# A change to a kernel

A Trainium2 kernel in raw Bass. Each change is traced through the code before it is run; then its result is given, and at the end why.

## The inputs

From the reference program:

~~~python
D_MODEL = 1024
BATCH = 1
SEQ = 256
DEPTH = 2
FOX_HEADS = 8
FOX_HEAD_DIM = 64
FOX_W = FOX_HEADS * FOX_HEAD_DIM
FORGET_BIAS_MEAN = 3.0
FORGET_W_SCALE = 0.1
RET_HEADS = 8
RET_QK_DIM = 64
RET_V_DIM = 128
RET_QK_W = RET_HEADS * RET_QK_DIM
RET_V_W = RET_HEADS * RET_V_DIM
RET_CHUNK = 128
MLA_HEADS = 8
MLA_Q_RANK = 384
MLA_KV_RANK = 256
MLA_NOPE_DIM = 64
MLA_ROPE_DIM = 32
MLA_V_DIM = 64
MLA_QK_DIM = MLA_NOPE_DIM + MLA_ROPE_DIM
MLA_V_W = MLA_HEADS * MLA_V_DIM
N_BRANCHES = 3
Q_BLOCK = 128
ROPE_THETA = 10000.0
RMS_EPS = 1e-6
D_FF = 3584
N_EXPERTS = 8
TOP_K = 2
N_DENSE = (DEPTH + 1) // 2
N_MOE = DEPTH // 2
IN_SPLITS = (FOX_W, FOX_W, FOX_W, FOX_HEADS,
             RET_QK_W, RET_QK_W, RET_V_W, RET_V_W,
             MLA_Q_RANK, MLA_KV_RANK, MLA_ROPE_DIM,
             N_BRANCHES * D_MODEL)
D_IN = 3 * FOX_W + FOX_HEADS + 2 * RET_QK_W + 2 * RET_V_W + MLA_Q_RANK + MLA_KV_RANK + MLA_ROPE_DIM + N_BRANCHES * D_MODEL
~~~

The reference program's inputs, by name, type and shape:

~~~text
x: float32 [1, 256, 1024]
norm_mix_w: float32 [2, 1024]
w_in: float32 [2, 1024, 8360]
fox_f_bias: float32 [2, 8]
ret_gn_w: float32 [2, 1024]
mla_q_norm_w: float32 [2, 384]
mla_kv_norm_w: float32 [2, 256]
mla_w_uq: float32 [2, 384, 768]
mla_w_uk: float32 [2, 256, 512]
mla_w_uv: float32 [2, 256, 512]
w_br_fox: float32 [2, 512, 1024]
w_br_ret: float32 [2, 1024, 1024]
w_br_mla: float32 [2, 512, 1024]
w_out: float32 [2, 1024, 1024]
norm_ffn_w: float32 [2, 1024]
dense_w_gate: float32 [1, 1024, 3584]
dense_w_up: float32 [1, 1024, 3584]
dense_w_down: float32 [1, 3584, 1024]
moe_w_router: float32 [1, 1024, 8]
moe_w_gate: float32 [1, 8, 1024, 3584]
moe_w_up: float32 [1, 8, 1024, 3584]
moe_w_down: float32 [1, 8, 3584, 1024]
final_norm_w: float32 [1024]
~~~

## The kernel

This version passes the check below. Parts that the changes do not touch are left out, as marked.

~~~python
from contextlib import ExitStack
import numpy as np
import concourse.bass as bass
from concourse import mybir
F32 = mybir.dt.float32
F32R = mybir.dt.float32r
I32 = mybir.dt.int32
ALU = mybir.AluOpType
ACT = mybir.ActivationFunctionType
AX = mybir.AxisListType
P = 128
D = 1024
SEQ = 256
# ... lines 14 to 16 left out
RET_K, RET_V = 64, 128
# ... lines 18 to 20 left out
D_FF = 3584
N_EXPERTS = 8
EPS = 1e-6
THETA = 10000.0
NB = SEQ // P
KC = D // P
# ... lines 27 to 35 left out
CONST_PARTS = dict(ident=P, causal=2 * P, cum=2 * P, decay=HEADS * 2 * P, ret_cos=NB * RET_K,
                   ret_sin=NB * RET_K, mla_cos=NB * ROPE, mla_sin=NB * ROPE, iota=P,
                   before=N_EXPERTS * N_EXPERTS)
# ... lines 39 to 45 left out
PARAM_AT = dict(mix=0, ffn=DEPTH * KC, gn=2 * DEPTH * KC, qn=3 * DEPTH * KC,
# ... lines 47 to 70 left out
MIX_RING = 4
FFN_RING = 6
PAIR_RING = 3
AHEAD = 2
FT = 512
N_FT = D_FF // FT
DENSE_STEP = 6
N_DENSE_TURNS = D_FF // 256 // 2
EXPERT_G = 6 * N_FT
# ... lines 80 to 88 left out
    def side(what, k=0):
# ... lines 90 to 157 left out
class Tiles:
    def __init__(self):
        self.number, self.act, self.dve = {}, [], []
        a = d = 0
        for layer in range(DEPTH):
            for step in PLAN:
                if step[0] == "turn" or (step[0] == "granule" and step[2] == 0):
                    self.number[layer, step[1]] = len(self.act)
                    by_act, by_dve = takers(step[1])
# ... lines 167 to 169 left out
TILES = Tiles()
# ... lines 171 to 181 left out
def right_in(step):
    if step[1] == "cumulate":
        yield "cumulate", 0
    elif step[1] == "softmax" and 1 <= step[2] < 17 or step[1] == "retention" and step[2]:
# ... lines 186 to 189 left out
def use_of_6(layer, what, k):
    return USE_OF_6[layer, what, k]
def use_of_7(layer, what, k):
    return USE_OF_7[layer, what, k]
def turn_count(layer, tile):
    return TURNS[layer, tile] + 1
# ... lines 196 to 204 stand in the diff
G_DENSE = MIX_G
G_MOE = G_MIX[1] + MIX_G
N_GRANULES = G_MOE + 2 * N_EXPERTS * EXPERT_G
class Stream:
    def __init__(self):
        self.slot, self.loads, self.before = [], [], []
        loads, last = [0] * FFN_RING, [None] * FFN_RING
        for g in range(N_GRANULES):
            if g < G_DENSE:
                s = g % MIX_RING
            elif g < G_MIX[1]:
# ... lines 216 to 225 left out
STREAM = Stream()
# ... lines 227 to 234 left out
EXPERT_ORDER = expert_order()
def build(nc, x, norm_mix_w, w_in, fox_f_bias, ret_gn_w, mla_q_norm_w, mla_kv_norm_w, mla_w_uq,
# ... lines 237 to 240 left out
    def sb(name, shape, dtype=F32):
        return ctx.enter_context(nc.sbuf_tensor(name, shape, dtype))
    def sem(name):
        return ctx.enter_context(nc.semaphore(name))
    with ctx:
        x_sb = sb("x_sb", [P, NB, D])
# ... lines 247 to 270 left out
        K = 1024
# ... lines 272 to 308 left out
        forget = sb("forget", [P, 4, NB, HEADS])
        bn = sb("bn", [P, HEADS, NB, 6])
        ret_stat = sb("ret_stat", [P, NB, HEADS, 2])
        ret_dev = sb("ret_dev", [P, NB, HEADS])
        prob_T = sb("prob_T", [P, 2, 384])
        raw_high = at("X", ARENA - 4 * GCOLS * 2, "raw_high", [P, FFN_RING - MIX_RING, GCOLS])
        d_silu = at("X", 0, "d_silu", [P, 2, 512])
        d_act = at("X", 4 * K, "d_act", [P, 2, 512])
        d_act_hi = at("X", 8 * K, "d_act_hi", [P, 2, 512], F32R)
        d_act_lo = at("X", 12 * K, "d_act_lo", [P, 2, 512], F32R)
# ... lines 319 to 325 stand in the diff
        xg_lo = at("X", 34 * K, "xg_lo", [P, KC, P], F32R)
        e_silu = at("X", 38 * K, "e_silu", [P, 2, FT])
        e_act = at("X", 42 * K, "e_act", [P, 2, FT])
        e_actT_hi = at("X", 46 * K, "e_actT_hi", [P, 2, 4, P], F32R)
        e_actT_lo = at("X", 50 * K, "e_actT_lo", [P, 2, 4, P], F32R)
        y_hi = at("X", 54 * K, "y_hi", [P, D], F32R)
        y_lo = at("X", 58 * K, "y_lo", [P, D], F32R)
        assert 62 * K <= ARENA - 4 * GCOLS * 2
        rt = at("X", 46 * K, "rt", [P, 6, NB, N_EXPERTS])
        pairs = at("X", 50 * K, "pairs", [P, 2, NB, N_EXPERTS, N_EXPERTS])
# ... lines 336 to 342 stand in the diff
            "consts_in", "small_in", "x_in", "rows_in", "final_in"))
        raw_in = [sem(f"raw_in{i}") for i in range(FFN_RING)]
        hi_split, lo_split = sem("hi_split"), sem("lo_split")
        granule_used = sem("granule_used")
        act_step, dve_step = sem("act_step"), sem("dve_step")
        params_turned, params_ready = sem("params_turned"), sem("params_ready")
        zeroed = sem("zeroed")
        router_hi_ready, router_lo_ready = sem("router_hi_ready"), sem("router_lo_ready")
        tile_act, tile_dve = sem("tile_act"), sem("tile_dve")
        turned_ready = sem("turned_ready")
        source_ready = sem("source_ready")
        deviation = sem("deviation")
        logits_abs, log_terms, forget_ready = sem("logits_abs"), sem("log_terms"), sem("forget_ready")
        scores_ready, scores_taken = sem("scores_ready"), sem("scores_taken")
# ... lines 357 to 371 stand in the diff
        stored = sem("stored")
        def const(name, *dims):
            v = cst[:, CONST_AT[name]:CONST_AT[name] + CONST_PARTS[name]]
            if len(dims) == 1:
                v = v.rearrange("p (a b) -> p a b", a=dims[0])
            return v
        ident = const("ident")
# ... lines 379 to 381 left out
        iota = const("iota")
        def channel_weights(what, layer, n):
            first = PARAM_AT[what] + layer * n
# ... lines 385 to 403 left out
            if tile.startswith("gate"):
# ... lines 405 to 413 left out
        GRANULE = {}
# ... lines 415 to 427 left out
        def expert_granule(p, e):
            what, i, half = EXPERT_ORDER[p]
            if what == "down":
                rows = slice(FT * i + 256 * half, FT * i + 256 * (half + 1))
                return 2, D, moe_w_down[0, e, rows, :].rearrange("(k p) c -> p k c", p=P)
            w = moe_w_gate if what == "gate" else moe_w_up
            return 4, FT, w[0, e, 512 * half:512 * (half + 1), FT * i:FT * (i + 1)].rearrange(
                "(k p) c -> p k c", p=P)
# ... lines 436 to 442 left out
        SOURCES = 8
# ... lines 444 to 459 left out
        def token_dst(tile, b):
            if tile == "ff":
                return forget[:, 0, b, :], HEADS
            if tile[:2] in ("uq", "rv"):
                n, buffer = int(tile[2]), mq[:, b].rearrange("p h d -> p (h d)") if tile[:2] == "uq" else rv[:, b]
                cols = 384 if tile[:2] == "uq" else 512
# ... lines 466 to 470 left out
        def turn_sources(tile):
# ... lines 472 to 474 left out
            else:
                if tile[:-1] in ("norm", "ffn", "oretT"):
                    src, first, n = (o_ret if tile[:-1] == "oretT" else normed), 4 * int(tile[-1]), 4
                elif tile[:-1] == "mergedT":
                    src, first, n = merged[int(tile[-1])], 0, 4
                else:
                    src, first, n = dict(cqT=(cq, 0, 3), ckvT=(ckvkr, 0, 2), rqT=(rq, 0, 4), rkT=(rk, 0, 4))[tile]
# ... lines 482 to 484 left out
        def turn_target(layer, tile):
# ... lines 486 to 492 left out
            first = 4 * int(tile[-1])
            weights = channel_weights(what, layer, KC)[first:first + 4] if what else None
            return hT_hi, hT_lo, weights, first, 4
        def plain_target(tile):
            if tile[:3] in ("mqT", "mkT"):
                first = 4 * int(tile[3])
# ... lines 499 to 502 left out
        def _(sp):
            sp.dma_start(cst[:], consts).then_inc(consts_in, 16)
            sp.dma_start(x_sb[:], x.rearrange("a (b p) d -> p (a b) d", p=P)).then_inc(x_in, 16)
            at_row = 0
            for w in (norm_mix_w, norm_ffn_w, ret_gn_w, mla_q_norm_w, mla_kv_norm_w):
                rows = w.rearrange("l (c p) -> (l c) p", p=P)
                n = rows.shape[0]
                sp.dma_start(params[at_row:at_row + n, :], rows).then_inc(small_in, 16)
                at_row += n
            sp.dma_start(forget_bias[:].rearrange("p l h -> p (l h)"),
                         fox_f_bias.rearrange("l h -> (l h)").partition_broadcast(P)).then_inc(small_in, 16)
            sp.dma_start(router_raw[:], moe_w_router[0].rearrange("(k p) e -> p k e", p=P)).then_inc(small_in, 16)
            def load(g, granule, loaded_before=None):
                s = STREAM.slot[g]
                n, cols, source = granule
                sp.dma_start(raw_slot(s)[:, 0:n * cols].rearrange("p (k c) -> p k c", k=n),
                             source).then_inc(raw_in[s], 16)
            def mixer(layer):
                for g in range(G_MIX[layer], G_MIX[layer] + MIX_G):
                    if STREAM.before[g] is not None:
                        sp.wait_ge(lo_split, STREAM.before[g] + 1)
                    load(g, GRANULE[g])
            mixer(0)
            for p in range(DENSE_STEP):
                if p < MIX_RING:
                    sp.wait_ge(lo_split, STREAM.before[G_DENSE + p] + 1)
                else:
                    sp.wait_ge(source_ready, SOURCES)
                load(G_DENSE + p, dense_granule(p, 0))
            with sp.Fori(1, N_DENSE_TURNS) as turn:
                for p in range(DENSE_STEP):
# ... lines 534 to 559 stand in the diff
            sp.dma_start(out.rearrange("a (b p) d -> p (a b) d", p=P), result[:]).then_inc(stored, 16)
            sp.wait_ge(stored, 16)
        @block.tensor
        def _(pe):
            mm = nc.tensor.matmul
            def three(dst, sides, moving, start, stop):
                mm(dst, sides[0], moving[0], start=start, stop=False)
                mm(dst, sides[0], moving[1], start=False, stop=False)
                return mm(dst, sides[1], moving[0], start=False, stop=stop)
            def split_arrived(g):
                pe.wait_ge(hi_split, g + 1)
                pe.wait_ge(lo_split, g + 1)
# ... lines 572 to 584 left out
            def granule(layer, g, tile, j, last):
                bank = 2 * (TILES.number[layer, tile] % 2)
                hi, lo, ready = operand(tile)
                n, cols, _ = GRANULE[g]
# ... lines 589 to 606 left out
                else:
                    for b in range(NB):
                        for k in range(n):
                            kk = 4 * j + k
# ... lines 611 to 613 left out
            def turn(layer, tile):
# ... lines 615 to 617 left out
                else:
                    pe.wait_ge(source_ready, SOURCES * layer + SOURCE_OF[tile])
                bank = 2 * (TILES.number[layer, tile] % 2)
# ... lines 621 to 685 left out
            def retention_values(layer, r):
# ... lines 687 to 694 left out
                mm(ps[:, 7, P:2 * P], pt[:, 2 * P:3 * P], rv[:, 1, vh], start=False, stop=True).then_inc(right_ready, 1)
            def side(layer, what, k):
                if what == "cumulate":
# ... lines 698 to 703 left out
                    mm(ps[:, 7, P:2 * P], log_f[:, 1], cum[:, 0:P], start=False, stop=True).then_inc(right_ready, 1)
# ... lines 705 to 728 left out
            nc.tensor.transpose(ps[:, 4, 0:N_PARAM], params[:], ident[0:N_PARAM, 0:N_PARAM]).then_inc(params_turned, 1)
# ... lines 730 to 735 left out
            with pe.Fori(0, N_DENSE_TURNS) as turn_no:
                g0 = turn_no * DENSE_STEP
                for p in range(DENSE_STEP):
                    g = G_DENSE + p
                    pe.wait_ge(hi_split, g0 + g + 1)
                    pe.wait_ge(lo_split, g0 + g + 1)
# ... lines 742 to 751 left out
                    else:
# ... lines 753 to 755 left out
                        for c in range(2):
                            for b in range(NB):
                                for n in range(2):
                                    tok = slice(SEQ * c + P * b, SEQ * c + P * (b + 1))
# ... lines 760 to 771 left out
            for b in range(NB):
                dst = ps[:, 4, N_EXPERTS * b:N_EXPERTS * (b + 1)]
                for k in range(KC):
                    tok = slice(P * b, P * (b + 1))
                    three(dst, (hT_hi[:, k, tok], hT_lo[:, k, tok]), (router_hi[:, k], router_lo[:, k]), k == 0, False)
                    i = mm(dst, hT_lo[:, k, tok], router_lo[:, k], start=False, stop=k == KC - 1)
            i.then_inc(logits_ready, 1)
            pe.wait_ge(chosen_ready, 1)
            chosen = [rt[:, CHOSEN, b] for b in range(NB)]
            own, whole = cum[:, 0:P], cum[:, P:2 * P]
            E8 = N_EXPERTS
            mm(ps[:, 5, 0:E8], own, chosen[0], start=True, stop=True)
            mm(ps[:, 5, E8:2 * E8], whole, chosen[0], start=True, stop=False)
# ... lines 785 to 832 stand in the diff
                                          (wh[:, c, cols], wl[:, c, cols]), i == 0 and f == 0,
                                          i == N_FT - 1 and f == 3)
                    else:
# ... lines 836 to 864 stand in the diff
            steps = [0]
            def then(i):
                steps[0] += 1
                i.then_inc(act_step, 1)
                act.wait_ge(act_step, steps[0])
            def split(g, turn=0, loads=0, used=0):
                s = STREAM.slot[g]
                act.wait_ge(raw_in[s], turn * (16 * loads) + 16 * STREAM.loads[g])
                if g >= PAIR_RING:
                    act.wait_ge(granule_used, turn * used + (g - PAIR_RING + 1))
                n = width(g)
                af(w_hi[:, g % PAIR_RING, 0:n], raw_slot(s)[:, 0:n], ACT.Copy).then_inc(hi_split, 1)
# ... lines 877 to 887 left out
            def take(layer, tile, g):
                bank = 2 * (TILES.number[layer, tile] % 2)
# ... lines 890 to 901 left out
                elif tile.startswith("gate"):
                    i = af(gates[gate_slot(tile)][:], ps[:, bank:bank + 2, :], ACT.Sigmoid)
                else:
                    dst, cols = token_dst(tile, 0)
                    i = af(dst, ps[:, bank, 0:cols], ACT.Copy)
                i.then_inc(tile_act, 1)
            def turned_tile(layer, tile):
                act.wait_ge(turned_ready, turn_count(layer, tile))
                bank = 2 * (TILES.number[layer, tile] % 2)
                hi, _, weights, first, n = turn_target(layer, tile)
# ... lines 912 to 922 left out
            def heads_split(layer, u):
                act.wait_ge(heads_ready, 4 * layer + u + 1)
                hi = ofoxT_hi if u < 2 else omlaT_hi
                af(hi[:, 2 * (u % 2):2 * (u % 2) + 2], ps[:, 4 + u % 2].rearrange("p (c t) -> p c t", c=2),
                   ACT.Copy).then_inc(heads_act, 1)
            def side(layer, what, k):
                if what in ("norm_mix", "norm_ffn"):
                    if what == "norm_mix" and layer == 0:
                        act.wait_ge(x_in, 16)
                    elif what == "norm_mix":
                        act.wait_ge(x_summed, 1)
# ... lines 934 to 936 left out
                elif what == "forget":
                    act.wait_ge(logits_abs, layer + 1)
                    then(af(forget[:, 2], forget[:, 1], ACT.Exp, scale=-1.0))
                    af(forget[:, 3], forget[:, 2], ACT.Ln, bias=1.0).then_inc(log_terms, 1)
# ... lines 941 to 947 left out
                elif what == "cumulate":
                    act.wait_ge(right_ready, use_of_7(layer, "cumulate", 0) + 1)
                    af(cum_T[:], ps[:, 7, 0:SEQ], ACT.Copy).then_inc(right_act, 1)
                elif what == "softmax":
                    if k < 16:
                        n = 16 * layer + k
                        act.wait_ge(row_max_ready, n + 1)
                        for b in range(NB):
                            cols = slice(P * b, P * b + P * (b + 1))
# ... lines 957 to 960 left out
                    if 1 <= k < 17:
                        act.wait_ge(right_ready, use_of_7(layer, "softmax", k - 1) + 1)
                        af(prob_T[:, (k - 1) % 2], ps[:, 7, 0:384], ACT.Copy).then_inc(right_act, 1)
                    if k >= 2 and (k - 2) % 4 == 3:
                        heads_split(layer, (k - 2) // 4)
                elif what == "retention" and k:
                    act.wait_ge(right_ready, use_of_7(layer, "retention", k - 1) + 1)
                    af(o_ret[:, :, RET_V * (k - 1):RET_V * k], ps[:, 7, 0:SEQ].rearrange("p (b e) -> p b e", b=NB),
                       ACT.Copy).then_inc(right_act, 1)
                elif what == "ret_norm":
                    act.wait_ge(ret_var_ready, HEADS * (layer + 1))
                    af(ret_dev[:], ret_stat[:, :, :, 1], ACT.Sqrt, bias=eps_col[:]).then_inc(ret_dev_ready, 1)
            def mixer(layer):
                g = G_MIX[layer]
                if layer == 0:
                    for first in range(AHEAD):
# ... lines 977 to 984 stand in the diff
                    elif step[0] == "turn":
                        turned_tile(layer, step[1])
                    else:
                        side(layer, *step[1:])
            act.wait_ge(zeroed, 1)
            act.wait_ge(small_in, 16 * 7)
            af(router_hi[:], router_raw[:], ACT.Copy).then_inc(router_hi_ready, 1)
            act.wait_ge(params_turned, 1)
            af(param_T[:], ps[:, 4, 0:N_PARAM], ACT.Copy).then_inc(params_ready, 1)
            act.wait_ge(params_ready, 1)
            mixer(0)
            with act.Fori(0, N_DENSE_TURNS) as turn_no:
                def silu(i):
                    act.wait_ge(granule_used, turn_no * DENSE_STEP + (G_DENSE + 2 * i + 1))
                    af(d_silu[:, i], ps[:, 2 * i, :], ACT.Silu).then_inc(d_silu_ready, 1)
                def hi_part(i):
                    act.wait_ge(d_act_ready, turn_no * 2 + (i + 3))
                    af(d_act_hi[:, i], d_act[:, i], ACT.Copy).then_inc(d_hi_ready, 1)
# ... lines 1003 to 1010 left out
                        hi_part(1)
            mixer(1)
            act.wait_ge(h_wide_ready, 1)
            af(h_hi[:], normed[:], ACT.Copy).then_inc(h_hi_ready, 1)
            act.wait_ge(logit_max_ready, 1)
# ... lines 1016 to 1052 stand in the diff
            last.then_inc(final_sq, 1)
            act.wait_ge(final_sq, 1)
            af(stat[:, 16:16 + NB], stat[:, 0:NB], ACT.Sqrt, bias=eps_col[:], scale=1.0 / D).then_inc(deviation, 1)
        @block.vector
        def _(dve):
            v = nc.vector
# ... lines 1059 to 1063 left out
            def split(g, turn=0, loads=0, used=0):
                s = STREAM.slot[g]
                dve.wait_ge(hi_split, turn * used + (g + 1))
                n = width(g)
                v.tensor_tensor(w_lo[:, g % PAIR_RING, 0:n], raw_slot(s)[:, 0:n],
                                w_hi.bitcast(F32)[:, g % PAIR_RING, 0:n], ALU.subtract).then_inc(lo_split, 1)
# ... lines 1070 to 1076 left out
            def take(layer, tile, g):
                bank = 2 * (TILES.number[layer, tile] % 2)
# ... lines 1079 to 1088 left out
                elif tile[:-1] in ("fox", "ret", "mla"):
                    branch, half = ("fox", "ret", "mla").index(tile[:-1]), int(tile[-1])
                    gate = f"gate{branch}{half}"
# ... lines 1092 to 1099 left out
                elif tile[:-1] == "out":
                    cols = slice(512 * int(tile[-1]), 512 * (int(tile[-1]) + 1))
                    i = v.tensor_tensor(x_sb[:, :, cols], x_sb[:, :, cols], ps[:, bank:bank + 2, :], ALU.add)
                else:
                    dst, cols = token_dst(tile, 1)
                    i = v.tensor_copy(dst, ps[:, bank + 1, 0:cols])
                i.then_inc(tile_dve, 1)
            def turned_tile(layer, tile):
                bank = 2 * (TILES.number[layer, tile] % 2)
                hi, lo, weights, first, n = turn_target(layer, tile)
# ... lines 1110 to 1138 left out
            def side(layer, what, k):
                if what in ("norm_mix", "norm_ffn"):
# ... lines 1141 to 1143 left out
                    i.then_inc(source_ready, 1)
                elif what == "forget":
# ... lines 1146 to 1150 left out
                    v.scalar_tensor_tensor(az, z, -1.0, z, ALU.mult, ALU.max).then_inc(logits_abs, 1)
                elif what == "latent_norm":
# ... lines 1153 to 1161 left out
                    i.then_inc(source_ready, 1)
                elif what == "cumulate":
                    dve.wait_ge(right_act, use_of_7(layer, "cumulate", 0) + 1)
                    v.tensor_scalar(neg_cum_T[:], cum_T[:], -1.0, None, ALU.mult).then_inc(neg_cum_ready, 1)
                elif what == "mla_rope_q":
                    tile_act_done(layer, "uq1")
                    dve.wait_ge(tile_dve, TILES.dve[TILES.number[layer, "uq1"]])
                    rope(mq[:, :, :, NOPE:], ROPE // 2, const("mla_cos"), const("mla_sin")).then_inc(source_ready, 1)
                elif what == "mla_make_k":
# ... lines 1171 to 1173 left out
                    v.tensor_copy(mk[:, :, :, NOPE:], kr.broadcast_to([P, NB, HEADS, ROPE])).then_inc(source_ready, 1)
                elif what in ("ret_rope_q", "ret_rope_k"):
# ... lines 1176 to 1178 left out
                    rope(t[:], RET_K // 2, const("ret_cos"), const("ret_sin")).then_inc(source_ready, 1)
                elif what == "softmax":
                    if k < 16:
# ... lines 1182 to 1186 left out
                        for b in range(NB):
                            cols = slice(P * b, P * b + P * (b + 1))
# ... lines 1189 to 1194 left out
                        v.tensor_scalar(stat[:, at_neg:at_neg + 2], stat[:, mx:mx + 2], -1.0, None,
                                        ALU.mult).then_inc(row_max_ready, 1)
                    if k < 16:
# ... lines 1198 to 1201 left out
                        for b in range(NB):
                            cols = slice(P * b, P * b + P * (b + 1))
# ... lines 1204 to 1224 left out
                elif what == "ret_norm":
                    dve.wait_ge(ret_dev_ready, layer + 1)
                    then(v.reciprocal(ret_dev[:], ret_dev[:]))
                    for b in range(NB):
                        for r in range(HEADS):
                            cols = slice(RET_V * r, RET_V * (r + 1))
                            i = v.tensor_scalar(o_ret[:, b, cols], o_ret[:, b, cols], ret_stat[:, b, r, 0:1],
                                                ret_dev[:, b, r:r + 1], ALU.subtract, ALU.mult)
                    then(i)
                    tile_act_done(layer, "rg1")
                    v.tensor_tensor(o_ret[:], o_ret[:], rg[:], ALU.mult).then_inc(source_ready, 1)
            def mixer(layer):
                g = G_MIX[layer]
                if layer == 0:
                    for first in range(AHEAD):
# ... lines 1240 to 1247 stand in the diff
                    elif step[0] == "turn":
                        turned_tile(layer, step[1])
                    else:
                        side(layer, *step[1:])
            v.memset(eps_col[:], EPS)
            v.memset(stat[:], 0.0)
# ... lines 1254 to 1259 left out
            with dve.Fori(0, N_DENSE_TURNS) as turn_no:
                def multiply(i):
                    dve.wait_ge(granule_used, turn_no * DENSE_STEP + (G_DENSE + 2 * i + 2))
                    dve.wait_ge(d_silu_ready, turn_no * 2 + (i + 1))
                    v.tensor_tensor(d_act[:, i], d_silu[:, i], ps[:, 2 * i + 1, :], ALU.mult).then_inc(d_act_ready, 1)
# ... lines 1265 to 1267 left out
                for p in range(DENSE_STEP):
                    split(G_DENSE + p + AHEAD, turn_no, 1, DENSE_STEP)
# ... lines 1270 to 1273 left out
                    if p == 3:
                        multiply(1)
                    if p == 4:
                        lo_part(1)
            dve.wait_ge(d_summed, 1)
            v.tensor_tensor(x_sb[:].rearrange("p b (n c) -> p (b n) c", n=2),
# ... lines 1280 to 1285 stand in the diff
                            ALU.mult).then_inc(h_wide_ready, 1)
            dve.wait_ge(h_hi_ready, 1)
            v.tensor_tensor(h_lo[:], normed[:], h_hi.bitcast(F32)[:], ALU.subtract).then_inc(h_lo_ready, 1)
            logits = rt[:, LOGITS]
            dve.wait_ge(logits_ready, 1)
            then(v.tensor_copy(logits, ps[:, 4, 0:NB * N_EXPERTS].rearrange("p (b e) -> p b e", b=NB)))
            then(v.tensor_reduce(stat[:, 42:44], logits, AX.X, ALU.max))
            v.tensor_scalar(stat[:, 44:46], stat[:, 42:44], -1.0, None, ALU.mult).then_inc(logit_max_ready, 1)
            full = [P, NB, N_EXPERTS, N_EXPERTS]
            other = logits.unsqueeze(2).broadcast_to(full)
            this = logits.unsqueeze(3).broadcast_to(full)
            before = const("before").rearrange("p (i j) -> p i j", i=N_EXPERTS)
# ... lines 1298 to 1306 left out
            then(v.tensor_reduce(stat[:, 52:54], rt[:, WEIGHTS], AX.X, ALU.add))
            then(v.reciprocal(stat[:, 54:56], stat[:, 52:54]))
            then(v.tensor_tensor(rt[:, WEIGHTS], rt[:, WEIGHTS],
                                 stat[:, 54:56].unsqueeze(2).broadcast_to([P, NB, N_EXPERTS]), ALU.mult))
            dve.wait_ge(ranks_ready, 1)
            then(v.tensor_tensor(rt[:, RANKS], rt[:, CHOSEN],
                                 ps[:, 5, 0:NB * N_EXPERTS].rearrange("p (b e) -> p b e", b=NB), ALU.mult))
            for half in range(2):
                dst = route[:, N_EXPERTS * half:N_EXPERTS * (half + 1)]
                v.tensor_scalar(dst[:, :, 0:2], rt[:, RANKS].rearrange("p b e -> p e b"), -1.0 - P * half, None, ALU.add)
                v.tensor_copy(dst[:, :, 2:4], rt[:, WEIGHTS].rearrange("p b e -> p e b"))
# ... lines 1318 to 1371 stand in the diff
            for b in range(NB):
                i = v.scalar_tensor_tensor(result[:, b], x_sb[:, b], stat[:, 24 + b:25 + b], final_row[:],
                                           ALU.mult, ALU.mult)
            i.then_inc(final_in, 1)
_INS = ["x", "norm_mix_w", "w_in", "fox_f_bias", "ret_gn_w", "mla_q_norm_w", "mla_kv_norm_w", "mla_w_uq",
        "mla_w_uk", "mla_w_uv", "w_br_fox", "w_br_ret", "w_br_mla", "w_out", "norm_ffn_w", "dense_w_gate",
# ... lines 1378 to 1396 left out
~~~

## The check

Each version is built for the chip and then run in the instruction-level simulator with its race detector on. The run must end, and the outputs must be finite and agree with the reference within bounds. A version can fail by a data race, a semaphore race, a deadlock, NaN or inf, wrong values, a read of memory that it has not written, or a refusal by the build. The simulator fills memory that was never written with NaN and refuses most reads of bytes that still belong to an earlier tile.

## Change 1, to the kernel above

~~~diff
--- before.py
+++ after.py
@@ -196,9 +196,14 @@
 def gate_slot(tile):
     branch, half = int(tile[4]), int(tile[5])
     return (branch + 3 * half) % 5
-MISC_USES = 1 + N_FT + 4
+N_PARTS = 4
+MISC_USES = N_PARTS + 1 + N_FT
 MISC_ACT = 1 + N_FT
-MISC_DVE = N_FT + 4
+MISC_DVE = N_PARTS + N_FT
+def misc_taken(u, E, half):
+    a = max(u - N_PARTS + 1, 0)
+    d = u + 1 if u < N_PARTS else u
+    return E * MISC_ACT + (1 + a), E * MISC_DVE + (1 + max(d, 0) + N_PARTS * half)
 LOGITS, EXPS, CHOSEN, BEATEN, WEIGHTS, RANKS = range(6)
 MIX_G = sum(s[0] == "granule" for s in PLAN)
 G_MIX = [0, MIX_G + N_DENSE_TURNS * DENSE_STEP]
@@ -319,7 +324,7 @@
         h_hi = at("X", 8 * K, "h_hi", [P, NB, D], F32R)
         h_lo = at("X", 16 * K, "h_lo", [P, NB, D], F32R)
         ffn_w_row = at("X", 24 * K, "ffn_w_row", [P, D])
-        route = sb("route", [P, 16, 4])
+        route = sb("route", [P, 2 * N_EXPERTS + 1, 4])
         onehot = at("X", 28 * K, "onehot", [P, NB, P], F32R)
         onehot_T = at("X", 29 * K, "onehot_T", [P, SEQ], F32R)
         xg_hi = at("X", 30 * K, "xg_hi", [P, KC, P], F32R)
@@ -336,7 +341,8 @@
         final_row = at("X", 0, "final_row", [P, D])
         result = at("X", 8 * K, "result", [P, NB, D])
         final_scratch = at("X", 16 * K, "final_scratch", [P, NB, D])
-        here = sb("here", [P, 4])
+        ranks_next = sb("ranks_next", [P, NB])
+        weights_here = sb("weights_here", [P, NB])
         most = sb("most", [P, 1], I32)
         ps = ctx.enter_context(nc.psum_tensor("ps", [P, 8, 512], F32))
         consts_in, small_in, x_in, rows_in, final_in = (sem(n) for n in (
@@ -357,15 +363,16 @@
         row_max_ready, prob_exp, prob_ready = sem("row_max_ready"), sem("prob_exp"), sem("prob_ready")
         right_ready, right_act, neg_cum_ready = sem("right_ready"), sem("right_act"), sem("neg_cum_ready")
         heads_ready, heads_act, heads_dve = sem("heads_ready"), sem("heads_act"), sem("heads_dve")
-        x_summed, here_ready, final_sq = sem("x_summed"), sem("here_ready"), sem("final_sq")
+        x_summed, final_sq = sem("x_summed"), sem("final_sq")
+        ranks_copied, weights_copied = sem("ranks_copied"), sem("weights_copied")
         ret_var_ready, ret_dev_ready = sem("ret_var_ready"), sem("ret_dev_ready")
         h_wide_ready, h_hi_ready, h_lo_ready = sem("h_wide_ready"), sem("h_hi_ready"), sem("h_lo_ready")
         d_opened, d_silu_ready, d_act_ready = sem("d_opened"), sem("d_silu_ready"), sem("d_act_ready")
         d_hi_ready, d_lo_ready, d_summed = sem("d_hi_ready"), sem("d_lo_ready"), sem("d_summed")
         logits_ready, logit_max_ready, logit_exp = sem("logits_ready"), sem("logit_max_ready"), sem("logit_exp")
         chosen_ready, ranks_ready, route_ready = sem("chosen_ready"), sem("ranks_ready"), sem("route_ready")
-        onehot_ready, gathered, xg_hi_ready, xg_lo_ready = (sem(n) for n in (
-            "onehot_ready", "gathered", "xg_hi_ready", "xg_lo_ready"))
+        onehot_ready, gathered_hi, gathered_lo, xg_hi_ready, xg_lo_ready = (sem(n) for n in (
+            "onehot_ready", "gathered_hi", "gathered_lo", "xg_hi_ready", "xg_lo_ready"))
         e_silu_ready, e_act_ready = sem("e_silu_ready"), sem("e_act_ready")
         misc_ready, misc_act, misc_dve = sem("misc_ready"), sem("misc_act"), sem("misc_dve")
         y_hi_ready, y_lo_ready = sem("y_hi_ready"), sem("y_lo_ready")
@@ -534,26 +541,33 @@
                     sp.wait_ge(lo_split, G_DENSE + p + 1 - DENSE_STEP + turn * DENSE_STEP)
                     load(G_DENSE + p, dense_granule(p, turn))
             mixer(1)
-            def expert_loads(e, E, first=False):
+            def expert_load(p, e, E):
+                sp.wait_ge(lo_split, E * EXPERT_G + (G_MOE + p + 1 - FFN_RING))
+                load(G_MOE + p, expert_granule(p % EXPERT_G, e))
+            for p in range(EXPERT_G):
+                if p < MIX_RING:
+                    sp.wait_ge(lo_split, STREAM.before[G_MOE + p] + 1)
+                    load(G_MOE + p, expert_granule(p, 0))
+                elif p < FFN_RING:
+                    if p == MIX_RING:
+                        sp.wait_ge(source_ready, 2 * SOURCES)
+                        sp.dma_start(ffn_w_row[:], norm_ffn_w[1].partition_broadcast(P)).then_inc(rows_in, 16)
+                    load(G_MOE + p, expert_granule(p, 0))
+                else:
+                    expert_load(p, 0, 0)
+            with sp.Fori(1, N_EXPERTS) as e:
                 for p in range(EXPERT_G):
-                    g = G_MOE + p
-                    if first and p < MIX_RING:
-                        sp.wait_ge(lo_split, STREAM.before[g] + 1)
-                    elif first and p < FFN_RING:
-                        if p == MIX_RING:
-                            sp.wait_ge(source_ready, 2 * SOURCES)
-                            sp.dma_start(ffn_w_row[:], norm_ffn_w[1].partition_broadcast(P)).then_inc(rows_in, 16)
-                    else:
-                        sp.wait_ge(lo_split, g + 1 - FFN_RING + E * EXPERT_G)
-                    load(g, expert_granule(p, e))
-            expert_loads(0, 0, first=True)
-            with sp.Fori(1, N_EXPERTS) as e:
-                expert_loads(e, e)
+                    expert_load(p, e, e)
+            for p in range(AHEAD):
+                expert_load(p, 0, N_EXPERTS)
             sp.wait_ge(route_ready, 1)
             many = sp.value_load(most[0:1, 0:1], min_val=0, max_val=SEQ)
             with sp.If(many > P):
-                with sp.Fori(0, N_EXPERTS) as e:
-                    expert_loads(e, e + N_EXPERTS)
+                with sp.Fori(0, N_EXPERTS - 1) as e:
+                    for p in range(AHEAD, EXPERT_G + AHEAD):
+                        expert_load(p, e if p < EXPERT_G else e + 1, e + N_EXPERTS)
+                for p in range(AHEAD, EXPERT_G + AHEAD):
+                    expert_load(p, N_EXPERTS - 1 if p < EXPERT_G else 0, 2 * N_EXPERTS - 1)
             sp.wait_ge(final_in, 1)
             sp.dma_start(final_row[:], final_norm_w.partition_broadcast(P)).then_inc(rows_in, 16)
             sp.wait_ge(final_in, 2)
@@ -785,48 +799,56 @@
             mm(ps[:, 5, E8:2 * E8], own, chosen[1], start=False, stop=True)
             mm(ps[:, 5, 2 * E8:3 * E8], whole, chosen[0], start=True, stop=False)
             mm(ps[:, 5, 2 * E8:3 * E8], whole, chosen[1], start=False, stop=True).then_inc(ranks_ready, 1)
-            def expert(E):
-                uses = [0]
-                def misc_bank():
-                    u = uses[0]
-                    uses[0] += 1
-                    pe.wait_ge(misc_act, E * MISC_ACT + (1 + min(max(u - 1, 0), MISC_ACT)))
-                    pe.wait_ge(misc_dve, E * MISC_DVE + (1 + max(u - 2, 0)))
-                    return 6 + u % 2
+            def misc_bank(u, E, half):
+                by_act, by_dve = misc_taken(u - 2, E, half)
+                pe.wait_ge(misc_act, by_act)
+                pe.wait_ge(misc_dve, by_dve)
+                return 6 + u % 2
+            def gather(E, part):
                 pe.wait_ge(onehot_ready, E + 1)
-                bank = misc_bank()
-                for b in range(NB):
-                    i = nc.tensor.transpose(ps[:, bank, P * b:P * (b + 1)], onehot.bitcast(F32)[:, b], ident)
-                i.then_inc(misc_ready, 1)
-                for part, h in enumerate((h_hi, h_lo)):
-                    for k in range(KC):
-                        for b in range(NB):
-                            i = mm(ps[:, 2 * part + k // 4, P * (k % 4):P * (k % 4 + 1)],
-                                   h[:, b, P * k:P * (k + 1)], onehot[:, b], start=b == 0, stop=b == NB - 1)
-                i.then_inc(gathered, 1)
-                pe.wait_ge(xg_hi_ready, E + 1)
-                pe.wait_ge(xg_lo_ready, E + 1)
+                if part == 1:
+                    pe.wait_ge(xg_hi_ready, E + 1)
+                for k in range(KC):
+                    for b in range(NB):
+                        i = mm(ps[:, 2 + k // 4, P * (k % 4):P * (k % 4 + 1)],
+                               (h_hi, h_lo)[part][:, b, P * k:P * (k + 1)], onehot[:, b],
+                               start=b == 0, stop=b == NB - 1)
+                i.then_inc((gathered_hi, gathered_lo)[part], 1)
+            def scatter(E, half):
+                pe.wait_ge(y_hi_ready, E + 1)
+                pe.wait_ge(y_lo_ready, E + 1)
+                for u in range(N_PARTS):
+                    b, n = u // 2, u % 2
+                    bank = misc_bank(u, E, half)
+                    cols = slice(512 * n, 512 * (n + 1))
+                    tok = slice(P * b, P * (b + 1))
+                    mm(ps[:, bank, :], onehot_T[:, tok], y_hi[:, cols], start=True, stop=False)
+                    mm(ps[:, bank, :], onehot_T[:, tok], y_lo[:, cols], start=False, stop=True).then_inc(misc_ready, 1)
+            def expert(E, half):
                 def turn_act(i):
                     pe.wait_ge(e_act_ready, E * N_FT + (i + 1))
-                    bank = misc_bank()
+                    bank = misc_bank(N_PARTS + 1 + i, E, half)
                     for c in range(4):
                         t = nc.tensor.transpose(ps[:, bank, P * c:P * (c + 1)], e_act[:, i % 2, P * c:P * (c + 1)], ident)
                     t.then_inc(misc_ready, 1)
-                for p, (what, i, half) in enumerate(EXPERT_ORDER):
+                pe.wait_ge(xg_lo_ready, E + 1)
+                for p, (what, i, part) in enumerate(EXPERT_ORDER):
                     g = G_MOE + p
-                    if what == "gate" and half == 0 and i >= 2:
+                    if what == "gate" and part == 0 and i >= 2:
                         pe.wait_ge(e_act_ready, E * N_FT + (i - 1))
-                    if what == "down" and half == 0:
+                    if what == "down" and part == 0:
                         if i == N_FT - 1:
                             turn_act(i)
-                        pe.wait_ge(misc_act, E * MISC_ACT + (1 + i + 2))
-                        pe.wait_ge(misc_dve, E * MISC_DVE + (1 + i + 1))
+                            gather(E + 1, 1)
+                        by_act, by_dve = misc_taken(N_PARTS + 1 + i, E, half)
+                        pe.wait_ge(misc_act, by_act)
+                        pe.wait_ge(misc_dve, by_dve)
                     pe.wait_ge(hi_split, E * EXPERT_G + (g + 1))
                     pe.wait_ge(lo_split, E * EXPERT_G + (g + 1))
                     if what == "down":
                         wh, wl = w_parts(g, D)
                         for c in range(2):
-                            f = 2 * half + c
+                            f = 2 * part + c
                             for n in range(2):
                                 cols = slice(512 * n, 512 * (n + 1))
                                 m = three(ps[:, 4 + n, :], (e_actT_hi[:, i % 2, f], e_actT_lo[:, i % 2, f]),
@@ -836,29 +858,34 @@
                         bank = 2 * (i % 2) + (what == "up")
                         wh, wl = w_parts(g, FT)
                         for k in range(4):
-                            kk = 4 * half + k
+                            kk = 4 * part + k
                             m = three(ps[:, bank, :], (xg_hi[:, kk], xg_lo[:, kk]), (wh[:, k], wl[:, k]),
                                       kk == 0, kk == KC - 1)
                     m.then_inc(granule_used, 1)
-                    if what == "gate" and half == 1 and i >= 1:
-                        turn_act(i - 1)
-                pe.wait_ge(y_hi_ready, E + 1)
-                pe.wait_ge(y_lo_ready, E + 1)
-                for b in range(NB):
-                    for n in range(2):
-                        bank = misc_bank()
-                        cols = slice(512 * n, 512 * (n + 1))
-                        tok = slice(P * b, P * (b + 1))
-                        mm(ps[:, bank, :], onehot_T[:, tok], y_hi[:, cols], start=True, stop=False)
-                        mm(ps[:, bank, :], onehot_T[:, tok], y_lo[:, cols], start=False, stop=True).then_inc(misc_ready, 1)
+                    if what == "gate" and part == 1:
+                        if i == 0:
+                            scatter(E, half)
+                        else:
+                            turn_act(i - 1)
+                    if what == "up" and part == 1 and i == 0:
+                        bank = misc_bank(N_PARTS, E, half)
+                        for b in range(NB):
+                            t = nc.tensor.transpose(ps[:, bank, P * b:P * (b + 1)], onehot.bitcast(F32)[:, b], ident)
+                        t.then_inc(misc_ready, 1)
+                    if what == "up" and part == 1 and i == N_FT - 1:
+                        pe.wait_ge(e_act_ready, E * N_FT + (N_FT - 1))
+                        gather(E + 1, 0)
+            def expert_pass(half):
+                with pe.Fori(0, N_EXPERTS) as e:
+                    expert(e + N_EXPERTS * half if half else e, half)
+                scatter(N_EXPERTS * (half + 1), half)
             pe.wait_ge(h_lo_ready, 1)
-            with pe.Fori(0, N_EXPERTS) as e:
-                expert(e)
-            pe.wait_ge(route_ready, 1)
+            gather(0, 0)
+            gather(0, 1)
+            expert_pass(0)
             many = pe.value_load(most[0:1, 0:1], min_val=0, max_val=SEQ)
             with pe.If(many > P):
-                with pe.Fori(0, N_EXPERTS) as e:
-                    expert(e + N_EXPERTS)
+                expert_pass(1)
         @block.scalar
         def _(act):
             af = nc.scalar.activation
@@ -977,8 +1004,7 @@
                         split(first)
                 for step in PLAN:
                     if step[0] == "granule":
-                        if g + AHEAD < G_MOE:
-                            split(g + AHEAD)
+                        split(g + AHEAD)
                         if step[3]:
                             take(layer, step[1], g)
                         g += 1
@@ -1016,37 +1042,41 @@
             for b in range(NB):
                 i = af(rt[:, EXPS, b], rt[:, LOGITS, b], ACT.Exp, bias=stat[:, 44 + b:45 + b])
             i.then_inc(logit_exp, 1)
-            def expert(E):
+            def gathered_part(E):
+                act.wait_ge(gathered_hi, E + 1)
+                af(xg_hi[:].rearrange("p (a k) t -> p a (k t)", a=2), ps[:, 2:4, :], ACT.Copy).then_inc(xg_hi_ready, 1)
+            def expert(E, half):
+                uses = E * MISC_USES + (N_PARTS * half + 1)
                 def turned_hi(i):
-                    act.wait_ge(misc_ready, E * MISC_USES + (i + 2))
-                    af(e_actT_hi[:, i % 2].rearrange("p a b -> p (a b)"), ps[:, 6 + (i + 1) % 2, :],
+                    u = N_PARTS + 1 + i
+                    act.wait_ge(misc_ready, uses + u)
+                    af(e_actT_hi[:, i % 2].rearrange("p a b -> p (a b)"), ps[:, 6 + u % 2, :],
                        ACT.Copy).then_inc(misc_act, 1)
-                for p in range(AHEAD):
-                    split(G_MOE + p, E, EXPERT_G // FFN_RING, EXPERT_G)
-                act.wait_ge(misc_ready, E * MISC_USES + 1)
-                af(onehot_T[:], ps[:, 6, 0:SEQ], ACT.Copy).then_inc(misc_act, 1)
-                act.wait_ge(gathered, E + 1)
-                af(xg_hi[:].rearrange("p (a k) t -> p a (k t)", a=2), ps[:, 0:2, :], ACT.Copy).then_inc(xg_hi_ready, 1)
-                for p, (what, i, half) in enumerate(EXPERT_ORDER):
-                    if p + AHEAD < EXPERT_G:
-                        split(G_MOE + p + AHEAD, E, EXPERT_G // FFN_RING, EXPERT_G)
-                    if what == "gate" and half == 1:
+                for p, (what, i, part) in enumerate(EXPERT_ORDER):
+                    split(G_MOE + p + AHEAD, E, EXPERT_G // FFN_RING, EXPERT_G)
+                    if what == "gate" and part == 1:
                         act.wait_ge(granule_used, E * EXPERT_G + (G_MOE + p + 1))
                         af(e_silu[:, i % 2], ps[:, 2 * (i % 2), :], ACT.Silu).then_inc(e_silu_ready, 1)
                         if i >= 1:
                             turned_hi(i - 1)
-                    if what == "down" and half == 1 and i == N_FT - 2:
+                    if what == "up" and part == 1 and i == 0:
+                        act.wait_ge(misc_ready, uses + N_PARTS)
+                        af(onehot_T[:], ps[:, 6 + N_PARTS % 2, 0:SEQ], ACT.Copy).then_inc(misc_act, 1)
+                    if what == "up" and part == 1 and i == N_FT - 1:
+                        gathered_part(E + 1)
+                    if what == "down" and part == 1 and i == N_FT - 2:
                         turned_hi(N_FT - 1)
                 act.wait_ge(granule_used, E * EXPERT_G + (G_MOE + EXPERT_G))
                 af(y_hi[:].rearrange("p (a c) -> p a c", a=2), ps[:, 4:6, :], ACT.Copy).then_inc(y_hi_ready, 1)
             act.sem_inc(misc_act, 1)
+            gathered_part(0)
             with act.Fori(0, N_EXPERTS) as e:
-                expert(e)
+                expert(e, 0)
             act.wait_ge(route_ready, 1)
             many = act.value_load(most[0:1, 0:1], min_val=0, max_val=SEQ)
             with act.If(many > P):
                 with act.Fori(0, N_EXPERTS) as e:
-                    expert(e + N_EXPERTS)
+                    expert(e + N_EXPERTS, 1)
             act.wait_ge(final_in, 1)
             for b in range(NB):
                 last = af(final_scratch[:, b], x_sb[:, b], ACT.Square, accum_out=stat[:, b:b + 1])
@@ -1240,8 +1270,7 @@
                         split(first)
                 for step in PLAN:
                     if step[0] == "granule":
-                        if g + AHEAD < G_MOE:
-                            split(g + AHEAD)
+                        split(g + AHEAD)
                         if step[3]:
                             take(layer, step[1], g)
                         g += 1
@@ -1280,6 +1309,10 @@
                             x_sb[:].rearrange("p b (n c) -> p (b n) c", n=2), ps[:, 4:8, :], ALU.add).then_inc(x_summed, 1)
             dve.wait_ge(x_summed, 1)
             mixer(1)
+            v.memset(onehot_T.bitcast(F32)[:], 0.0)
+            v.memset(y_hi.bitcast(F32)[:], 0.0).then_inc(y_hi_ready, 1)
+            v.memset(y_lo.bitcast(F32)[:], 0.0).then_inc(y_lo_ready, 1)
+            v.memset(route[:], -1.0)
             dve.wait_ge(rows_in, 16)
             dve.wait_ge(turned_ready, turn_count(1, "ffn1"))
             v.tensor_tensor(normed[:], normed[:], ffn_w_row[:].unsqueeze(1).broadcast_to([P, NB, D]),
@@ -1318,54 +1351,66 @@
             then(v.tensor_reduce(stat[:, 56:57], ps[:, 5, 2 * N_EXPERTS:3 * N_EXPERTS], AX.X, ALU.max))
             v.tensor_copy(most[:], stat[:, 56:57]).then_inc(route_ready, 1)
             dve.wait_ge(route_ready, 1)
-            def expert(e, E):
-                dve.wait_ge(misc_dve, E * MISC_DVE + 1)
-                v.tensor_copy(here[:].unsqueeze(1), route[:, bass.ds(E, 1), :]).then_inc(here_ready, 1)
-                dve.wait_ge(here_ready, E + 1)
+            def make_onehot(E):
+                v.tensor_copy(ranks_next[:].unsqueeze(1), route[:, bass.ds(E, 1), 0:2]).then_inc(ranks_copied, 1)
+                dve.wait_ge(ranks_copied, E + 1)
                 for b in range(NB):
-                    i = v.tensor_scalar(onehot[:, b], iota, here[:, b:b + 1], None, ALU.is_equal)
+                    i = v.tensor_scalar(onehot[:, b], iota, ranks_next[:, b:b + 1], None, ALU.is_equal)
                 i.then_inc(onehot_ready, 1)
-                for p in range(AHEAD):
-                    split(G_MOE + p, E, EXPERT_G // FFN_RING, EXPERT_G)
-                dve.wait_ge(gathered, E + 1)
+            def gathered_part(E):
+                dve.wait_ge(gathered_lo, E + 1)
                 v.tensor_copy(xg_lo[:].rearrange("p (a k) t -> p a (k t)", a=2), ps[:, 2:4, :]).then_inc(xg_lo_ready, 1)
+            def add_result(E, half):
+                for u in range(N_PARTS):
+                    b, cols = u // 2, slice(512 * (u % 2), 512 * (u % 2 + 1))
+                    dve.wait_ge(misc_ready, E * MISC_USES + (N_PARTS * half + 1 + u))
+                    v.scalar_tensor_tensor(x_sb[:, b, cols], ps[:, 6 + u % 2, :], weights_here[:, b:b + 1],
+                                           x_sb[:, b, cols], ALU.mult, ALU.add).then_inc(misc_dve, 1)
+            def expert(E, half):
+                uses = E * MISC_USES + (N_PARTS * half + 1)
                 def turned_lo(i):
-                    dve.wait_ge(misc_act, E * MISC_ACT + (1 + i + 2))
-                    v.tensor_tensor(e_actT_lo[:, i % 2].rearrange("p a b -> p (a b)"), ps[:, 6 + (i + 1) % 2, :],
+                    u = N_PARTS + 1 + i
+                    dve.wait_ge(misc_act, misc_taken(u, E, half)[0])
+                    v.tensor_tensor(e_actT_lo[:, i % 2].rearrange("p a b -> p (a b)"), ps[:, 6 + u % 2, :],
                                     e_actT_hi.bitcast(F32)[:, i % 2].rearrange("p a b -> p (a b)"),
                                     ALU.subtract).then_inc(misc_dve, 1)
-                for p, (what, i, half) in enumerate(EXPERT_ORDER):
-                    if p + AHEAD < EXPERT_G:
-                        split(G_MOE + p + AHEAD, E, EXPERT_G // FFN_RING, EXPERT_G)
-                    if what == "gate" and half == 1 and i >= 1:
+                for p, (what, i, part) in enumerate(EXPERT_ORDER):
+                    split(G_MOE + p + AHEAD, E, EXPERT_G // FFN_RING, EXPERT_G)
+                    if what == "gate" and part == 1 and i == 0:
+                        add_result(E, half)
+                        dve.wait_ge(misc_dve, misc_taken(N_PARTS - 1, E, half)[1])
+                        v.tensor_copy(weights_here[:].unsqueeze(1), route[:, bass.ds(E, 1), 2:4]).then_inc(weights_copied, 1)
+                    if what == "gate" and part == 1 and i >= 1:
                         turned_lo(i - 1)
-                    if what == "up" and half == 1:
+                    if what == "up" and part == 1:
                         dve.wait_ge(granule_used, E * EXPERT_G + (G_MOE + p + 1))
                         dve.wait_ge(e_silu_ready, E * N_FT + (i + 1))
                         v.tensor_tensor(e_act[:, i % 2], e_silu[:, i % 2], ps[:, 2 * (i % 2) + 1, :],
                                         ALU.mult).then_inc(e_act_ready, 1)
-                    if what == "down" and half == 1 and i == N_FT - 2:
+                    if what == "down" and part == 1 and i == 0:
+                        dve.wait_ge(misc_ready, uses + N_PARTS)
+                        make_onehot(E + 1)
+                    if what == "down" and part == 1 and i == N_FT - 2:
                         turned_lo(N_FT - 1)
-                dve.wait_ge(y_hi_ready, E + 1)
+                        gathered_part(E + 1)
+                dve.wait_ge(y_hi_ready, E + 2)
                 v.tensor_tensor(y_lo[:].rearrange("p (a c) -> p a c", a=2), ps[:, 4:6, :],
                                 y_hi.bitcast(F32)[:].rearrange("p (a c) -> p a c", a=2),
                                 ALU.subtract).then_inc(y_lo_ready, 1)
-                for b in range(NB):
-                    for n in range(2):
-                        u = 2 * b + n
-                        dve.wait_ge(misc_ready, E * MISC_USES + (9 + u))
-                        cols = slice(512 * n, 512 * (n + 1))
-                        v.scalar_tensor_tensor(x_sb[:, b, cols], ps[:, 6 + u % 2, :], here[:, 2 + b:3 + b],
-                                               x_sb[:, b, cols], ALU.mult, ALU.add).then_inc(misc_dve, 1)
+            def expert_pass(half):
+                v.memset(weights_here[:], 0.0)
+                with dve.Fori(0, N_EXPERTS) as e:
+                    expert(e + N_EXPERTS * half if half else e, half)
+                dve.wait_ge(weights_copied, N_EXPERTS * (half + 1))
+                add_result(N_EXPERTS * (half + 1), half)
+                dve.wait_ge(misc_dve, misc_taken(N_PARTS - 1, N_EXPERTS * (half + 1), half)[1])
             dve.sem_inc(misc_dve, 1)
-            with dve.Fori(0, N_EXPERTS) as e:
-                expert(e, e)
-            dve.wait_ge(misc_dve, N_EXPERTS * MISC_DVE + 1)
+            make_onehot(0)
+            gathered_part(0)
+            expert_pass(0)
             many = dve.value_load(most[0:1, 0:1], min_val=0, max_val=SEQ)
             with dve.If(many > P):
-                with dve.Fori(0, N_EXPERTS) as e:
-                    expert(e, e + N_EXPERTS)
-                dve.wait_ge(misc_dve, 2 * N_EXPERTS * MISC_DVE + 1)
+                expert_pass(1)
             dve.sem_inc(final_in, 1)
             dve.wait_ge(rows_in, 32)
             scales(NB)
~~~

### Trace

1. Hunks in diff order.
- Constants: `MISC_USES` 12, `MISC_ACT` 8, `MISC_DVE` 11, and the helper `misc_taken`.
- SBUF: `route` gains a 17th row; `here` becomes `ranks_next` and `weights_here`.
- Semaphores: `here_ready` and `gathered` go; `ranks_copied`, `weights_copied`, `gathered_hi` and `gathered_lo` come.
- SP: expert loads run two granules ahead across experts.
- PE: `gather` moves into the previous expert on banks 2,3; `scatter` moves into the next expert; misc banks 6,7 are renumbered.
- ACT and DVE mixers: the `G_MOE` guard goes. ACT expert follows the new order.
- DVE: new memsets of `onehot_T`, `y_hi`, `y_lo`, `route` and `weights_here`; new `make_onehot`, `add_result` and `expert_pass`.

2. Stream. Mixer 1 now splits G_MOE and G_MOE+1. Expert E splits p+2 for p = 0..41, so p = 40,41 split G_MOE+42,43. With E = 7 the `hi_split` target is 7·42+G_MOE+43 = 8·42+G_MOE+1, the first granule of E = 8. SP supplies it with `expert_load(p, 0, N_EXPERTS)` before reading `most`. The If block loads p = 2..43 per expert, the last two from `e + 1`, and closes with two spare loads of expert 0. 42 is divisible by 3 and 6, so slots repeat. `STREAM.loads` is filled in omitted lines; its growth of 7 per 42 granules is what the expert loop already used. The counts agree.

3. Misc counts. Uses per expert: u = 0..3 scatter, 4 one-hot transpose, 5..11 activations. ACT takes u = 4..11 (8). DVE takes u = 0..3 and 5..11 (11). After `turned_hi(5)`, u = 10, ACT has reached E·8+1+7; `misc_taken(10)` gives a = 7, the same. For DVE, d = 10: four adds plus six lows. u = 4 on bank 6 waits for d = 3, covering u = 2. u = 6 waits for a = 1, d = 4, covering u = 4. u = 0 waits for every use of the previous expert. The final scatter at E = 8, half 0 waits for 65 and 89; expert 8 with half 1 waits for 93 on DVE, four adds later. These close.

4. Banks 2,3. Gate/up i = 5 uses them, i = 6 uses 0,1. `gather(E + 1, 0)` runs after up 6 and waits for `E * N_FT + (N_FT - 1)`, hence product 5, whose DVE instruction had waited for silu 5. The low gather waits for `xg_hi_ready` E+2, after ACT's read. Expert E+1 starts with `pe.wait_ge(xg_lo_ready, E + 1)` in its own numbering, so gate 1 cannot overtake DVE's read. Does the gather destroy live `xg`? It sits after up 6, the last reader, and the Trainium skill says matmuls complete in program order.

5. Could the new order deadlock? The body of `expert_order` is left out; down i after gate i+1 and gate/up 6 before down 5 fit the waits. `make_onehot(E + 1)` at down 0 waits for u = 4, issued after up 0. PE's gather wants that one-hot only after up 6. At p = 39 ACT and DVE split 41 before waiting for the last turn, so PE can finish down 5 and reach `turn_act(6)`. `gathered_lo` follows on PE without new splits. No cycle appears.

6. The first scatter. `onehot_T`, `y_hi` and `y_lo` are zeroed, and the latter two increment `y_hi_ready` and `y_lo_ready`. Could ACT's increment satisfy PE's wait for 1 instead? ACT's first comes after all 42 granules of expert 0, which follow that scatter on PE. The memsets sit in X at 29K and 54K to 62K, straight after mixer 1; DVE's last turned tile needs PE's transpose and ACT's high part, and SP treats X as free from `2 * SOURCES`. The exact waits of `turned_tile` are left out, but the low part must follow both.

7. `most` on PE: the `route_ready` wait is gone. PE waited for `onehot_ready`, incremented by DVE after `dve.wait_ge(route_ready, 1)`. Ordered. `route` row 16 holds -1, which never equals `iota`; index E+1 reaches 16 at most, inside 17 rows.

8. `weights_here`. Expert E adds the previous result, so the copy must follow the adds: `dve.wait_ge(misc_dve, misc_taken(N_PARTS - 1, E, half)[1])` orders the overwrite. The read in the next expert has no direct wait on `weights_copied`; is the copy complete by then? Later DVE products raise `e_act_ready`, PE waits for them, and DVE waits for PE's and ACT's later signals. That chain closes it. The final add waits for `weights_copied` outright.

9. Who orders the other writer, `v.memset(weights_here[:], 0.0)`? It increments nothing. The next readers are the four `v.scalar_tensor_tensor(... weights_here[:, b:b + 1] ...)` of the first expert's `add_result`. Between stand `split(G_MOE+2)` and `split(G_MOE+3)`, which increment `lo_split`, and DVE waits for `hi_split` and `misc_ready`. Does any of those waits descend from a DVE instruction after the memset?
- `misc_ready` 1 comes from scatter(0), after gate granules p = 0,1. Their low parts were split inside mixer 1, `xg_lo_ready` 1 precedes the memset, and `y_lo_ready` 1 precedes it too.
- ACT's split of G_MOE+3 waits for `granule_used` of p = 0 and a load whose SP wait is on older splits.
So no chain returns from after the memset.

10. Does queue order itself cover it? The Trainium skill's Vector page says the drain does not make a same-engine read-after-write safe and names a per-partition scalar operand as the stale case; it also says one intervening DVE op removed the staleness measured. Two splits do intervene, so values would probably come out right on the chip. That is an observation about timing, whereas a detector judging by semaphores sees a write and a read with no completion edge. The kernel treats such pairs that way: `ranks_copied` is waited for directly after its copy, and `then` waits after each dependent step. Whether the loop entry adds a drain is not shown.

11. The second pass repeats it: the wait before the memset orders the earlier reads, yet nothing orders expert 8's first add after the memset. The last reads of `x_sb` are covered by the final `misc_dve` wait before `final_in`.

12. Weighing: counts, banks and stream close, and no deadlock or wrong value is found. The one open place is the memset of `weights_here` read as a scalar operand in `add_result(0)` with no semaphore between. If the detector demands a completion edge on one engine, the forecast is a data race there, in the first expert; if intervening Vector instructions or the loop entry count as order, the version passes.

Verdict before the run: it fails with a data race (chance of passing: 36 in 100).

### Result

The version failed with a data race.

~~~text
RaceCondition: Single-core race (core 0)
READ(weights_here) without proper synchronization with prior op WRITE(weights_here) which is DVE instruction #810, but this READ is only synchronized with DVE instructions through #809.
Prior Instruction I-10102 : DVE Memset out=[dt.float32@weights_here_set:[[2, 128], [1, 2]]] mode=Const constant=0 
Current Instruction I-10123 : DVE TensorScalarPtr wait:S[misc_ready]>=R[DVE_tmp_10120] out=[dt.float32@x_sb_set:[[2048, 128], [1, 512]]] in=[dt.float32@ps_set+3072:[[4096, 128], [1, 512]], dt.float32@weights_here_set:[[2, 128], [1, 1]], dt.float32@x_sb_set:[[2048, 128], [1, 512]]] op0=AluOpType.mult reverse0=False op1=AluOpType.add reverse1=False apply_transpose=False is_tensor_scalar_addr=False is_scalar_tensor_tensor=True is_tensor_tensor_scan=False negate_second_output=False  update:S[misc_dve]++1
~~~

## Trying a fix

Steps 9 to 11 found this fault: DVE memset #810 writes `weights_here`, while the TensorScalarPtr behind `misc_ready` is synchronized only through #809. Each pass's memset needs a completion wait; `weights_copied` can count it, and its final wait must then count one more per pass.

~~~diff
--- before.py
+++ after.py
@@ -1399,8 +1399,9 @@
                                 ALU.subtract).then_inc(y_lo_ready, 1)
             def expert_pass(half):
-                v.memset(weights_here[:], 0.0)
+                v.memset(weights_here[:], 0.0).then_inc(weights_copied, 1)
+                dve.wait_ge(weights_copied, (N_EXPERTS + 1) * half + 1)
                 with dve.Fori(0, N_EXPERTS) as e:
                     expert(e + N_EXPERTS * half if half else e, half)
-                dve.wait_ge(weights_copied, N_EXPERTS * (half + 1))
+                dve.wait_ge(weights_copied, (N_EXPERTS + 1) * (half + 1))
                 add_result(N_EXPERTS * (half + 1), half)
                 dve.wait_ge(misc_dve, misc_taken(N_PARTS - 1, N_EXPERTS * (half + 1), half)[1])
~~~

Each pass adds one memset and eight copies to `weights_copied`: the waits are 1 and 9, then 10 and 18. Both sit inside `expert_pass`, so a skipped second pass leaves no count owed. DVE waits before its first add, and the memset needs only earlier DVE work, so no cycle arises. The remaining risk is a later race or wrong value that the stop at the first add hid, since nothing past it has run. Chance of passing: 82 in 100.

The patched version passed the check.

The pass confirms that waiting for the memset's own increment removes the reported race and that the new counts close in the simulator; the patched version was not run on a chip. The patch cures the fault. It adds one wait of DVE on its own memset in each pass and leaves the order of the change's work as it was. Whether the run entered the second pass is not shown, so the waits for 10 and 18 may be untested.

## Why change 1 failed

The rule comes from the message: program order on DVE does not order a write before a read, so a write that increments nothing needs an explicit drain behind it, or an increment by a later compute instruction of that engine in the chain that the reader waits for. A skill page agrees that DVE's drain does not make a same-engine read-after-write safe. Before the change the weights came in with the copy to `here`, which was followed at once by `dve.wait_ge(here_ready, E + 1)`.

On a chip harm is unclear: the Vector page measured that one intervening DVE op removed the staleness, and two `split` subtractions intervene here.

The trace in hindsight. The forecast was right, by the right cause. Step 9 decided it, by following `misc_ready` and the split waits back and finding none that descends from the memset; step 10 added the Vector page's rule. The failing run settles step 10's open doubt: neither intervening Vector instructions nor the loop entry count as order for the detector. That run stopped before step 11's second pass; in the patched version the wait for 10 orders that memset. Step 8's indirect chain for the copies stays as it was in the patched version, and the pass supports it in the simulator. Steps 2 and 5 rested partly on left-out lines (`STREAM.loads`, `expert_order`); the pass supports them there too, as far as the run went through them. One clause of step 6 is false: not all 42 granules of expert 0 follow the first scatter on PE, since the two gate 0 granules come before it, as step 9 says; its conclusion holds, because ACT's increment waits for the last of the 42.

To carry over. When a change adds a write on an engine other than PE that a later instruction of the same engine reads, such as an initializing memset before a loop, check that the first reader waits, directly or through a chain, for an increment by the write itself or by a later compute instruction of that engine, or that an explicit drain stands between them. Other instructions in between that the reader's waits do not lead back to are not such an edge.
